# A change to a kernel

A Trainium2 kernel in raw Bass for eight cores. Each change is traced through the code before it is run; then its result is given, and at the end why.

## The inputs

From the reference program:

~~~python
D_MODEL = 2048
BATCH = 4
SEQ = 2048
DEPTH = 2
DEC_BATCH = 128
DEC_SEQ = 1
PAST_LEN = 16384
PAGE_SIZE = 128
N_MIXERS = 2
CHUNK = 128
E_A = D_MODEL
H_A = 8
DH_A = E_A // H_A
E_B = D_MODEL
CONV_K = 3
D_FF = ((8 * D_MODEL // 3 + 255) // 256) * 256
D_PLE = 256
N_A = (DEPTH + 1) // 2
N_B = DEPTH // 2
EPS = 1e-6
kernel_name = "hybrid_gmlp_shortconv_macaron_decode_step"
def setup_inputs(seed: int = 0) -> dict:
    key = jax.random.key(seed)
    ks = iter(jax.random.split(key, 40))
    def nrm(shape, scale):
        return jax.random.normal(next(ks), shape, jnp.float32) * scale
    def gain(shape):
        return 1.0 + 0.05 * jax.random.normal(next(ks), shape, jnp.float32)
    return {
        "x_prompt": nrm((BATCH, SEQ, D_MODEL), 1.0),
        "x_sample": nrm((DEC_BATCH, DEC_SEQ, D_MODEL), 1.0),
        "state_conv": nrm((N_B, DEC_BATCH, CONV_K - 1, E_B), 1.0),
        "p_prompt": nrm((DEPTH, BATCH, SEQ, D_PLE), 1.0),
        "p_sample": nrm((DEPTH, DEC_BATCH, DEC_SEQ, D_PLE), 1.0),
        "ffn1_norm": gain((DEPTH, D_MODEL)),
        "ffn1_w_gate": nrm((DEPTH, D_MODEL, D_FF), D_MODEL ** -0.5),
        "ffn1_w_up": nrm((DEPTH, D_MODEL, D_FF), D_MODEL ** -0.5),
        "ffn1_w_down": nrm((DEPTH, D_FF, D_MODEL), D_FF ** -0.5),
        "mix_norm": gain((DEPTH, D_MODEL)),
        "a_w_in": nrm((N_A, D_MODEL, 2 * E_A), D_MODEL ** -0.5),
        "a_ln_g": gain((N_A, E_A)),
        "a_ln_b": nrm((N_A, E_A), 0.02),
        "a_w_s": nrm((N_A, H_A, CHUNK, CHUNK), CHUNK ** -0.5),
        "a_b_s": 1.0 + nrm((N_A, H_A, CHUNK), 0.1),
        "a_w_out": nrm((N_A, E_A, D_MODEL), E_A ** -0.5),
        "c_w_in": nrm((N_B, D_MODEL, 3 * E_B), D_MODEL ** -0.5),
        "c_w_conv": nrm((N_B, CONV_K, E_B), CONV_K ** -0.5),
        "c_w_out": nrm((N_B, E_B, D_MODEL), E_B ** -0.5),
        "ffn2_norm": gain((DEPTH, D_MODEL)),
        "ffn2_w_gate": nrm((DEPTH, D_MODEL, D_FF), D_MODEL ** -0.5),
        "ffn2_w_up": nrm((DEPTH, D_MODEL, D_FF), D_MODEL ** -0.5),
        "ffn2_w_down": nrm((DEPTH, D_FF, D_MODEL), D_FF ** -0.5),
        "ple_norm": gain((DEPTH, D_MODEL)),
        "ple_w_gate": nrm((DEPTH, D_MODEL, D_MODEL), D_MODEL ** -0.5),
        "ple_w_proj": nrm((DEPTH, D_PLE, D_MODEL), D_PLE ** -0.5),
        "final_norm": gain((D_MODEL,)),
    }
~~~

## The kernel

This version passes the check below. Parts that the changes do not touch are left out, as marked.

~~~python
import contextlib
import numpy as np
import concourse.bass as bass
import concourse.mybir as mybir
from concourse.bass_utils import run_bass_kernel_spmd
F32 = mybir.dt.float32
BF16 = mybir.dt.bfloat16
F16 = mybir.dt.float16
AF = mybir.ActivationFunctionType
ALU = mybir.AluOpType
D = 2048
DFF = 5632
NCH = 16
NF = 44
DPLE = 256
NMAIN = 1024
NEXT = 2
NSAMP = 16
C_EXT = NMAIN
C_SAMP = NMAIN + NEXT
NTOK = C_SAMP + NSAMP
TH = 1044
NH = TH // 2
NS = NH // 2
TT = [(0, 348), (348, 348), (696, 348)]
GROUPS = [(0, 512), (512, 512), (1024, TH - 1024)]
PIECES = [(0, 8), (8, 16), (16, 24), (24, 34), (34, 44)]
KP = 8
MAXJ = 5
SMAX = 64.0
EPS = 1e-6
N_CORES = 8
SCRATCH = 4096
PAGE = 32
NPAGE = 229376 // PAGE
G_FFN1, G_MIX, G_FFN2, G_PLE = 0, 2, 4, 6
G_LNG, G_LNB, G_WC = 8, 9, 10
G_FIN = 13
G_W0 = 14
NGRP = 15
def span_of(ap):
    t = ap.tensor
    size = 2 if t.dtype in (BF16, F16) else 4
    pitch = ap.ap[0][0]
    at = ap.offset % pitch
    dims = [(s, n) for s, n in ap.ap[1:] if n > 1]
    starts = [at]
    while len(dims) > 1 and len(starts) * dims[0][1] <= 128:
        s, n = dims.pop(0)
        starts = [a + s * i for a in starts for i in range(n)]
    reach = sum(s * (n - 1) for s, n in dims) + 1
    if t.name.startswith("ps"):
        return [(NPAGE + a // 512, NPAGE + (a + reach - 1) // 512 + 1) for a in starts]
    base = t.manual_sbuf_range[0]
    return [((base + a * size) // PAGE, (base + (a + reach) * size - 1) // PAGE + 1) for a in starts]
class Sync:
# ... lines 57 to 69 left out
    def _sem(self, key, name):
        if key not in self.sems:
            self.sems[key] = self.es.enter_context(self.nc.semaphore(name))
# ... lines 73 to 77 left out
    def _learn(self, eng, k, v):
        kn = self.known[eng]
        if kn.get(k, 0) < v:
            kn[k] = v
        for k2, v2 in self.seen[k].get(v, {}).items():
            if kn.get(k2, 0) < v2:
                kn[k2] = v2
# ... lines 85 to 115 left out
    def _spans(aps):
        return [s for ap in aps for s in span_of(ap)]
    def op(self, eng, reads, writes, emit):
        rs, ws = self._spans(reads), self._spans(writes)
        self._waits(eng, rs, ws)
        inst = emit()
        self.cnt[eng] += 1
        inst.then_inc(self.sems[eng], 1)
        self._record(eng, self.cnt[eng], eng, rs, ws)
    def dma(self, queue, reads, writes, semkey, emit):
        rs, ws = self._spans(reads), self._spans(writes)
        self._sem(semkey, "s_" + "_".join(str(k) for k in semkey))
        self._waits(queue, rs, ws)
        inst = emit()
        self.cnt[semkey] += 16
        inst.then_inc(self.sems[semkey], 16)
        self._record(semkey, self.cnt[semkey], queue, rs, ws)
        self.dma_events[semkey] = self.cnt[semkey]
    def finish(self):
        deps = {e: self.cnt[e] for e in ("pe", "act", "dve", "pool") if self.cnt[e] > 0}
        deps.update(self.dma_events)
        self._wait_all("sp", deps)
def build_program():
    nc = bass.Bass("TRN2", target_bir_lowering=False, dynamic_dma_scratch_size=SCRATCH)
    def din(name, shape):
        return nc.dram_tensor(name, list(shape), F32, kind="ExternalInput").ap()
    def dout(name, shape):
        return nc.dram_tensor(name, list(shape), F32, kind="ExternalOutput").ap()
# ... lines 144 to 169 left out
    def place(size):
        a = at[0]
        at[0] = a + (size + 31) // 32 * 32
        assert at[0] <= nc.sbuf_usable_end, at[0]
        return a
    names = {}
    def view(name, shape, dt, off):
        names[name] = names.get(name, 0) + 1
        return nc.alloc_sbuf_tensor_at("%s_v%d" % (name, names[name]), [128] + list(shape), dt, offset=off)
    def new(name, shape, dt):
        size = (2 if dt in (BF16, F16) else 4)
        for n in shape:
            size *= n
        return view(name, shape, dt, place(size))
# ... lines 184 to 192 left out
    XB = 7 * KP * NH * 2
    HB = 7 * MAXJ * NH * 2
    XNB = NCH * TH * 2
    VB = (TH * 4 + 31) // 32 * 32
    HV = (NH * 4 + 31) // 32 * 32
    ARENA_SIZE = XB + XNB + VB
    AR = place(ARENA_SIZE)
    W0 = place(36864)
    RAW = {0: W0, 1: W0 + 20480, 2: W0 + 28672}
    NEW = {1: W0 + 8192, 0: W0 + 14336}
    SLOT = [W0, W0 + 4096, W0 + 8192]
    MI = place(0)
    MISC_SIZE = nc.sbuf_usable_end - MI
    rstdF = view("rstdF", [TH], F32, MI)
    sF = view("sF", [TH], F32, MI + VB)
    NT = 5
    tbuf = [view("tb", [NH], F32, MI + 2 * VB + i * HV) for i in range(NT)]
    b12 = view("b12", [NH], F16, MI + 2 * VB + NT * HV)
    sgr = view("sgr", [2, TH], F16, MI + VB)
    SQC = (MI + MISC_SIZE - VB) // 32 * 32
    s2 = view("s2", [TH], F32, SQC)
    assert 2 * VB + NT * HV + NH * 2 <= MISC_SIZE
    assert 2 * VB + NT * HV + HV <= MISC_SIZE, (MISC_SIZE, 2 * VB + NT * HV + HV, VB, HV)
    sqs_ffn = [view("sqt", [TH], BF16, MI + 2 * VB + (NT - 1 + i) * HV) for i in range(2)]
    sqs_std = [view("sqt", [TH], BF16, MI + 2 * VB + i * HV) for i in range(2)]
    acc_ffn = view("acc", [TH], F32, MI + VB)
    acc_std = view("acc", [TH], F32, W0 + 20480)
    acc_ple = view("acc", [TH], F32, W0 + 28672)
    def x_ops(off):
        return view("xop", [7, KP, NH], F16, AR + off)
    def h_ops(off):
        return view("hop", [7, MAXJ, NH], F16, AR + off)
    plan = []
    def plan_std(name, l, k0, nk, c0):
        plan.append(("std", name, l, k0, nk, c0))
    def plan_ffn(nm, l):
# ... lines 229 to 234 left out
    def plan_ple(l):
        for d in range(NCH):
            plan_std("ple_g", l, 0, 16, d * 128)
            plan_std("ple_p", l, 0, 2, d * 128)
# ... lines 239 to 256 left out
    with contextlib.ExitStack() as es:
        S = Sync(nc, es)
        E = es.enter_context
        ps = E(nc.psum_tensor("ps", [128, 8, 512], F32))
        psb = ps[:].bitcast(BF16)
        def bank(b, n=512, p=128):
            return ps[0:p, b, 0:n]
        PA, PB, S0, S1 = [0, 1, 2], [3, 4, 5], 6, 7
        def gcol(g, c):
            return colt[:, g * 16 + c:g * 16 + c + 1]
        def tt(eng, out, a, b, op):
            e = S.engs[eng]
            S.op(eng, [a, b], [out], lambda: e.tensor_tensor(out=out, in0=a, in1=b, op=op))
        def stt(eng, out, a, scalar, b, op0, op1, more=()):
            e = S.engs[eng]
            S.op(eng, [a, b, *more], [out], lambda: e.scalar_tensor_tensor(
                out=out, in0=a, scalar=scalar, in1=b, op0=op0, op1=op1))
        def tsc(eng, out, a, scalar, op, more=()):
            e = S.engs[eng]
            S.op(eng, [a, *more], [out], lambda: e.tensor_scalar(out=out, in0=a, scalar1=scalar, scalar2=None, op0=op))
        def act(out, a, func, more=(), **kw):
            S.op("act", [a, *more], [out], lambda: nc.scalar.activation(out=out, in_=a, func=func, **kw))
        def load(key, out, src, **kw):
            S.dma("sp", [], [out], key, lambda: nc.sync.dma_start(out=out, in_=src, **kw))
        def store(key, dst, a):
            S.dma("sp", [a], [], key, lambda: nc.sync.dma_start(out=dst, in_=a))
        load(("cst", 0), colt[:], cols)
        for t, v in ((ones_f, 1.0), (ones_b, 1.0), (mean_f, 1.0 / D), (mean_b, 1.0 / D), (mean_q, 4.0 / D)):
            S.op("dve", [], [t[:]], lambda t=t, v=v: nc.vector.memset(t[:], v))
        wst = {"issued": 0, "used": 0, "nstd": 0, "nffn": 0}
        place_of = {}
        owner = np.full(NPAGE, -1, np.int32)
        def own(ap, i):
            return all((owner[a:b] == i).all() for a, b in span_of(ap))
        def wissue():
            i = wst["issued"]
            ent = plan[i]
            if ent[0] == "std":
                _, name, l, k0, nk, c0 = ent
                if plan[i - 1][0] == "ffn":
                    wst["nstd"] = 0
                s = wst["nstd"] % 3
                wst["nstd"] += 1
                t = view("wsl", [16, 128], BF16, SLOT[s])
                src = wd[name][l].rearrange("(k p) c -> p k c", p=128)[:, k0:k0 + nk, c0:c0 + 128]
                dst, key = t[:, 0:nk, :], ("wl", s)
            else:
                _, nm, kind, l, nk, j = ent
                first = i == 0 or plan[i - 1][0] == "std"
                if first:
                    wst["nffn"] = 0
                n = wst["nffn"]
                wst["nffn"] += 1
                s = (2, 0, 1)[n % 3]
                t = view("raw", [4, nk, 128], F16, RAW[s])
                if kind == "d":
                    f0, d = j
                    src = bass.AP(wd[nm, "d", l].tensor, f0 * 128 * D + d * nk * 512 * 128, [[nk * 512, 128], [1, nk * 512]])
                else:
                    src = wd[nm, kind, l][j]
                dst, key = t[:].rearrange("p a k c -> p (a k c)"), ("wr", s)
            S.dma("pool", [], [dst], key, lambda: nc.gpsimd.dma_start(out=dst, in_=src))
            for a, b in span_of(dst):
                owner[a:b] = i
            place_of[i] = t
            wst["issued"] += 1
        def wpump(upto):
            while wst["issued"] < min(len(plan), upto + 1):
                i = wst["issued"]
                if i > 0 and plan[wst["used"]][0] != plan[i][0] and not (plan[i][0] == "ffn" and plan[i - 1][0] == "std"):
                    return
                wissue()
        def wget(*ent):
            i = wst["used"]
            assert plan[i] == ent, (i, plan[i], ent)
            wpump(i + 2)
            wst["used"] += 1
            t = place_of.pop(i)
            assert own(t[:, 0:ent[4], :], i)
            return t
        def mm_group(ws, nk, rhs, pset, tile_major=False, split_last=False):
            def run(ks, tis):
                def emit():
                    last = None
                    for k in ks:
                        for ti in tis:
                            t0, tn = TT[ti]
                            last = nc.tensor.matmul(ps[:, pset[ti], 0:tn], lhsT=ws[:, k, :], rhs=rhs[:, k, t0:t0 + tn],
                                                    start=(k == 0), stop=(k == nk - 1))
                    return last
                S.op("pe", [ws[:, ks[0]:ks[-1] + 1, :]] + [rhs[:, k, TT[ti][0]:TT[ti][0] + TT[ti][1]] for k in ks for ti in tis],
                     [ps[:, pset[ti], 0:TT[ti][1]] for ti in tis], emit)
            if tile_major:
                for ti in range(3):
                    run(list(range(nk - 1)), [ti])
                    run([nk - 1], [ti])
            elif split_last:
                run(list(range(nk - 1)), [0, 1, 2])
                run([nk - 1], [0, 1, 2])
            else:
                run(list(range(nk)), [0, 1, 2])
        def evac3(fn):
            for ti, (t0, tn) in enumerate(TT):
                fn(ti, t0, tn)
        nst = {"spec": None, "acc": None}
        def norm_sq(c):
            sq = sqs_std[c % 2]
            act(sq[:, 0:1024], h[:, c, 0:1024], AF.Square)
            act(sq3[:, c, :], h[:, c, 1024:TH], AF.Square)
        def norm_mm(c, lhs=None, banks=(S0, S1), c0=0, c1=NCH - 1):
            sq = sqs_std[c % 2]
            lhs = mean_b if lhs is None else lhs
            for b, t0 in zip(banks, (0, 512)):
                S.op("pe", [sq[:, t0:t0 + 512], lhs[:]], [bank(b)], lambda b=b, t0=t0: nc.tensor.matmul(
                    bank(b), lhsT=lhs[:], rhs=sq[:, t0:t0 + 512], start=(c == c0), stop=(c == c1)))
        def norm_mm3(b, lhs, n):
            def emit3():
                last = None
                for c in range(n):
                    last = nc.tensor.matmul(ps[:, b, 0:TH - 1024], lhsT=lhs[:], rhs=sq3[:, c, :], start=(c == 0),
                                            stop=(c == n - 1))
                return last
            S.op("pe", [sq3[:, 0:n, :], lhs[:]], [bank(b, TH - 1024)], emit3)
        def acc_sq(c):
            if c == 0:
                act(nst["acc"][:], h[:, c, :], AF.Square)
                return
            sq = sqs_std[c % 2]
            act(sq[:], h[:, c, :], AF.Square)
            tt("dve", nst["acc"][:], sq[:], nst["acc"][:], ALU.add)
        def make_xn(c, eng="act"):
            kind, g, dst = nst["spec"]
            if eng == "act":
                act(dst[:, c, :], h[:, c, :], AF.Copy, more=[gcol(g, c)], scale=gcol(g, c))
            else:
                tsc(eng, dst[:, c, :], h[:, c, :], gcol(g, c), ALU.mult, more=[gcol(g, c)])
        def make_xt(i):
            kind, g, xo = nst["spec"]
            c0, c1 = 2 * i, 2 * i + 1
            tmp = view("xt12", [NH], F16, XT12 + (i % 2) * HV)
            def hs(out, c, n):
                stt("dve", out, h[:, c, n * NH:(n + 1) * NH], gcol(g, c), sF[:, n * NH:(n + 1) * NH], ALU.mult, ALU.mult,
                    more=[gcol(g, c)])
            hs(xo[:, 0, i, :], c0, 0)
            hs(xo[:, 1, i, :], c1, 0)
            hs(tmp[:], c0, 1)
            tt("dve", xo[:, 4, i, :], tmp[:], xo[:, 0, i, :], ALU.subtract)
            hs(xo[:, 2, i, :], c1, 1)
            tt("dve", xo[:, 5, i, :], xo[:, 2, i, :], xo[:, 4, i, :], ALU.subtract)
            tt("dve", xo[:, 6, i, :], xo[:, 2, i, :], tmp[:], ALU.subtract)
            tt("dve", xo[:, 3, i, :], xo[:, 1, i, :], xo[:, 5, i, :], ALU.subtract)
        XT12 = MI + 2 * VB + 2 * HV
        assert XT12 + 2 * HV <= SQC
        def h_next(d):
            if nst["spec"][0] == "std":
                make_xn(d)
            elif nst["spec"][0] == "ffn" and d % 2 == 1:
                make_xt(d // 2)
        def root(r, t, parts, eps):
            for a, sl in parts:
                act(r[:, sl], a, AF.Ln, bias=eps)
            act(r[:], r[:], AF.Exp, scale=-0.5)
            act(t[:], r[:], AF.Square, scale=0.5 ** 0.5)
            act(r[:], r[:], AF.Copy, scale=-1.0)
        def newton(v):
            stt("dve", rstdF[:], v[:], -1.5, rstdF[:], ALU.add, ALU.mult)
        def norm_finish(mode):
            kind = nst["spec"][0]
            if mode == "acc":
                for b, (t0, tn) in zip((S0, S1, 5), GROUPS):
                    S.op("pe", [nst["acc"][:, t0:t0 + tn], mean_f[:]], [bank(b, tn)], lambda b=b, t0=t0, tn=tn: nc.tensor.matmul(
                        bank(b, tn), lhsT=mean_f[:], rhs=nst["acc"][:, t0:t0 + tn], start=True, stop=True))
            else:
                norm_mm(NCH - 1)
                norm_mm3(5, mean_b, NCH)
            parts = [(bank(b, tn), slice(t0, t0 + tn)) for b, (t0, tn) in zip((S0, S1, 5), GROUPS)]
            if kind == "ffn":
                for pb, sl in parts:
                    stt("dve", sF[:, sl], pb, EPS, s2[:, sl], ALU.add, ALU.mult)
                root(rstdF, s2, [(sF[:], slice(0, TH))], 0.0)
                tt("dve", sF[:], sF[:], s2[:], ALU.mult)
                newton(sF)
            else:
                root(rstdF, sF, parts, EPS)
                for pb, sl in parts:
                    stt("dve", sF[:, sl], pb, EPS, sF[:, sl], ALU.add, ALU.mult)
                newton(sF)
            if kind == "std":
                tsc("dve", sF[:], rstdF[:], SMAX, ALU.min)
                act(s2[:], sF[:], AF.Square)
            nst["spec"] = None
        def h_add3(d, pset):
            evac3(lambda ti, t0, tn: tt("dve", h[:, d, t0:t0 + tn], bank(pset[ti], tn), h[:, d, t0:t0 + tn], ALU.add))
        def out_proj(name, rhs):
            nst["acc"] = acc_std
            for d in range(NCH):
                ws = wget("std", name, 0, 0, 16, d * 128)
                pset = PA if d % 2 == 0 else PB
                mm_group(ws, 16, rhs, pset)
                h_add3(d, pset)
                if d == NCH - 1:
                    ffn_begin()
                h_next(d)
                acc_sq(d)
            norm_finish("acc")
        fst = {"t": 0, "nt": NT, "ready": False}
        def tnew():
            t = tbuf[fst["t"] % fst["nt"]]
            fst["t"] += 1
            return t
        def halves(t):
            return t[:].rearrange("p (a b) -> p a b", a=2)
        def slot_ap(s):
            return ps[:, 2 * s:2 * s + 2, 0:NS]
        def h2(ap):
            return ap.rearrange("p (a b) -> p a b", a=2)
        def product(lhs, rhs, s, nk, start, ks=None, each=False):
            ks = list(range(nk)) if ks is None else ks
            def emit(sub):
                last = None
                for k in sub:
                    for a in range(2):
                        last = nc.tensor.matmul(ps[:, 2 * s + a, 0:NS], lhsT=lhs[:, k, :], rhs=rhs[:, k, a * NS:(a + 1) * NS],
                                                start=(start and k == 0), stop=(k == nk - 1),
                                                skip_group_check=not start)
                return last
            for sub in ([[k] for k in ks] if each else [ks]):
                S.op("pe", [lhs[:, sub[0]:sub[-1] + 1, :], rhs[:, sub[0]:sub[-1] + 1, :]], [slot_ap(s)],
                     lambda sub=sub: emit(sub))
        def flush():
            run("defer")
        def ffn_begin():
            fst.update(free=[0, 1, 2, 3], prev=None, defer=[], late=[], late_act=[], n=0, nw={}, prep=[], nt=NT, ready=True)
            i = wst["used"]
            wpump(i)
            prep_weights(i)
            prep_step(4)
        def prep_weights(i):
            nk = plan[i][4]
            raw = place_of[i]
            assert own(raw[:], i)
            nw = view("nw", [3, KP, 128], F16, NEW[fst["n"] % 2])
            fst["n"] += 1
            fl = lambda ap: ap.rearrange("p k c -> p (k c)")
            a11, a12, a21, a22 = (fl(raw[:, q]) for q in range(4))
            s1, s2, s4 = (fl(nw[:, q, 0:nk]) for q in range(3))
            fst["prep"] = [lambda: tt("dve", s1, a21, a22, ALU.add),
                           lambda: tt("dve", s2, s1, a11, ALU.subtract),
                           lambda: tt("dve", s4, a12, s2, ALU.subtract),
                           lambda: tt("dve", a21, a11, a21, ALU.subtract)]
            fst["nw"][i] = nw
        def prep_step(n=1):
            for _ in range(min(n, len(fst["prep"]))):
                fst["prep"].pop(0)()
        def run(name):
            q, fst[name] = fst[name], []
            for f in q:
                f()
        def unit(ent, rhs, evac, early=None, first=False, joint=False):
# ... lines 516 to 520 left out
            L = {1: raw[:, 0], 2: raw[:, 1], 7: raw[:, 2], 4: raw[:, 3], 5: nw[:, 0], 6: nw[:, 1], 3: nw[:, 2]}
            R = {1: rhs[:, 0], 2: rhs[:, 1], 3: rhs[:, 2], 4: rhs[:, 3], 5: rhs[:, 4], 6: rhs[:, 5], 7: rhs[:, 6]}
            prev = fst["prev"]
            X, Y, W = (fst["free"].pop(0) for _ in range(3))
            def copy(t, s):
                act(halves(t), slot_ap(s), AF.Copy)
            def tell(q, t):
                if early is not None:
                    early(q, t)
            t1 = None
            if first or joint:
                t1, t5 = tnew(), tnew()
                for ks in ([[k] for k in range(nk)] if first else [list(range(nk - 1)), [nk - 1]]):
                    for n, s in ((1, X), (5, Y), (2, W)):
                        product(L[n], R[n], s, nk, True, ks=ks)
                        if n == 5 and prev is not None:
                            prev()
# ... lines 538 to 548 left out
                tell(3, t5)
                prev()
            wst["used"] += 1
            wpump(i + 2)
            tU = tnew()
            product(L[6], R[6], X, nk, False)
            copy(tU, X)
# ... lines 556 to 559 left out
            if i + 1 < len(plan) and plan[i + 1][0] == "ffn":
                prep_weights(i + 1)
            evac(0, t1, slot_ap(W))
            fst["free"].append(W)
            prep_step()
            product(L[3], R[3], Y, nk, False)
            evac(1, tU, slot_ap(Y))
            fst["free"].append(Y)
            prep_step()
            product(L[7], R[7], X, nk, False)
            evac(3, t5, slot_ap(X))
            prep_step(2)
            def last_product():
                product(L[4], R[4], X, nk, False)
                evac(2, None, slot_ap(X))
                fst["free"].append(X)
            fst["prev"] = last_product
            place_of.pop(i)
        def ffn(nm, l, xo, ho):
            assert fst["ready"]
            fst["ready"] = False
            quarter = [(0, 0), (0, 1), (1, 0), (1, 1)]
            def rn(ni):
                return rstdF[:, ni * NH:(ni + 1) * NH]
            def evac_gate(q, t, psl):
                mi, ni = quarter[q]
                if t is None:
                    t = tnew()
                    tt("dve", halves(t), psl, h2(rn(ni)), ALU.mult)
                    flush()
                else:
                    tt("dve", halves(t), psl, halves(t), ALU.add)
                    flush()
                    tt("dve", t[:], t[:], rn(ni), ALU.mult)
                act(t[:], t[:], AF.Silu)
                fst["defer"].append(lambda: stt("dve", sgr[:, mi, ni * NH:(ni + 1) * NH], t[:], 0.5, rn(ni), ALU.mult, ALU.mult))
            def evac_up(jj):
                def evac(q, t, psl):
                    mi, ni = quarter[q]
                    dst = {0: ho[:, 0, jj, :], 1: b12[:], 2: ho[:, 1, jj, :], 3: ho[:, 2, jj, :]}[q]
                    sg = sgr[:, mi, ni * NH:(ni + 1) * NH]
                    if t is None:
                        flush()
                        tt("dve", h2(dst), psl, h2(sg), ALU.mult)
                    else:
                        tt("dve", halves(t), psl, halves(t), ALU.add)
                        flush()
                        tt("dve", dst, t[:], sg, ALU.mult)
                    if q == 1:
                        tt("dve", ho[:, 4, jj, :], b12[:], ho[:, 0, jj, :], ALU.subtract)
                    elif q == 3:
                        tt("dve", ho[:, 5, jj, :], ho[:, 2, jj, :], ho[:, 4, jj, :], ALU.subtract)
                        tt("dve", ho[:, 6, jj, :], ho[:, 2, jj, :], b12[:], ALU.subtract)
                    elif q == 2:
                        tt("dve", ho[:, 3, jj, :], ho[:, 1, jj, :], ho[:, 5, jj, :], ALU.subtract)
                return evac
            def hq(d2, q):
                mi, ni = quarter[q]
                return h[:, 2 * d2 + mi, ni * NH:(ni + 1) * NH]
            def early_down(d2):
                def early(q, t):
                    tt("pool" if q == 3 else "dve", hq(d2, q), t[:], hq(d2, q), ALU.add)
                return early
            def acc_pair(d2):
                a, b = sqs_ffn
                if d2 == 0:
                    tt("dve", acc_ffn[:], a[:], b[:], ALU.add)
                else:
                    tt("dve", a[:], a[:], b[:], ALU.add)
                    tt("dve", acc_ffn[:], a[:], acc_ffn[:], ALU.add)
            def evac_down(d2, final):
                def evac(q, t, psl):
                    hh = hq(d2, q)
                    tt("dve", h2(hh), psl, h2(hh), ALU.add)
                    if not final:
                        return
                    if q == 1:
                        run("late")
                        done(2 * d2)
                    elif q == 2:
                        fst["late_act"].append(lambda: done(2 * d2 + 1))
                        fst["late"].append(lambda: acc_pair(d2))
                def done(d):
                    act(sqs_ffn[d % 2][:], h[:, d, :], AF.Square)
                    h_next(d)
                return evac
            start = True
            for f0, f1 in PIECES:
# ... lines 648 to 652 left out
                for d2 in range(NCH // 2):
                    if d2 == 0:
                        flush()
                        if final:
                            nst["acc"] = acc_ffn
                    if d2 == 1 and final:
                        fst["nt"] = NT - 1
                    unit(("ffn", nm, "d", l, (f1 - f0) // 2, (f0, d2)), ho, evac_down(d2, final), early=early_down(d2),
                         joint=(d2 == 0))
            fst["prev"]()
            fst["prev"] = None
            run("late_act")
            run("late")
            norm_finish("acc")
        def ple(l, xn, pT, mode):
            nst["acc"] = acc_ple
            sig = [view("sig", [TH], F32, NEW[0] + i * VB) for i in range(2)]
            tmp = view("pletmp", [TH], F32, NEW[0] + 2 * VB)
            for d in range(NCH):
                ws = wget("std", "ple_g", l, 0, 16, d * 128)
                mm_group(ws, 16, xn, PA, tile_major=True)
                if d > 0 and mode == "pe":
                    norm_mm(d - 1)
                sb = sig[d % 2]
                evac3(lambda ti, t0, tn: tt("dve", sb[:, t0:t0 + tn], bank(PA[ti], tn), rstdF[:, t0:t0 + tn], ALU.mult))
                act(sb[:], sb[:], AF.Sigmoid)
                ws = wget("std", "ple_p", l, 0, 2, d * 128)
                mm_group(ws, 2, pT, PB)
                evac3(lambda ti, t0, tn: tt("dve", tmp[:, t0:t0 + tn], bank(PB[ti], tn), sb[:, t0:t0 + tn], ALU.mult))
                tt("dve", h[:, d, :], tmp[:], h[:, d, :], ALU.add)
                if d == NCH - 1 and l == 0:
                    ffn_begin()
                h_next(d)
                if mode == "pe":
                    norm_sq(d)
                else:
                    acc_sq(d)
            norm_finish(mode)
        def gmlp_setup(step, wmT, bias2, wsn, bsb, ident_f, tri_f):
            if step == 0:
                load(("g", 0), wsn[:].rearrange("p h t -> p (h t)"), wst_in)
                load(("g", 1), bsb[:].rearrange("p h t -> p (h t)"), bass.AP(a_b_s.tensor, 0, [[0, 128], [1, 8 * 128]]))
                load(("cst", 1), ident_f[:], identd)
                load(("cst", 2), tri_f[:], trid)
            elif step == 2:
                S.op("dve", [ident_f[:]], [ident_b[:]], lambda: nc.vector.tensor_copy(out=ident_b[:], in_=ident_f[:]))
                for hh in range(8):
                    tt("dve", wmT[:, hh, :], wsn[:, hh, :], tri_f[:], ALU.mult)
            elif step == 3:
                def emit():
                    last = None
                    for hh in range(8):
                        last = nc.tensor.matmul(ps[:, (S0, S1)[hh // 4], (hh % 4) * 128:(hh % 4 + 1) * 128], lhsT=ones_b[:],
                                                rhs=wmT[:, hh, :], start=True, stop=True)
                    return last
                S.op("pe", [wmT[:], ones_b[:]], [bank(S0), bank(S1)], emit)
                for c in range(NCH):
                    hh = c // 2
                    stt("dve", bias2[:, c, :], ps[:, (S0, S1)[hh // 4], (hh % 4) * 128:(hh % 4 + 1) * 128], gcol(G_LNB, c),
                        bsb[:, hh, :], ALU.mult, ALU.add, more=[gcol(G_LNB, c)])
        def gmlp(xn, buf2, off):
# ... lines 714 to 739 left out
            for c in range(NCH):
                ws = wget("std", "a_in", 0, 0, 16, D + c * 128)
                pset = PA if c % 2 == 0 else PB
                mm_group(ws, 16, xn, pset, tile_major=(c == 0))
                pmb = ug[c % 2]
                evac3(lambda ti, t0, tn: tt("dve", pmb[:, t0:t0 + tn], bank(pset[ti], tn), rstdF[:, t0:t0 + tn], ALU.mult))
                act(buf2[:, c, 0:C_SAMP], pmb[:, 0:C_SAMP], AF.Gelu_apprx_tanh)
# ... lines 747 to 751 left out
            def chunk_n(j):
                return 128 if j < 8 else NEXT
# ... lines 754 to 756 left out
                def emit_tr():
                    last = None
                    for c in range(NCH):
                        last = nc.tensor.transpose(out=pv[c // 8][0:n, (c % 8) * 128:(c % 8 + 1) * 128],
                                                   in_=buf2[:, c, c0:c0 + n], identity=ident_b[:])
                    return last
# ... lines 763 to 799 left out
            def emit_sst():
                last = None
                for c in range(NCH):
                    last = nc.tensor.matmul(ps[:, S0, 0:32], lhsT=ones_f[:], rhs=vsf[:, c, :], start=(c == 0),
                                            stop=(c == NCH - 1))
                return last
# ... lines 806 to 827 left out
        def sconv(xn, buf2, off):
            g = [off]
            def ct(name, shape):
                t = view(name, shape, F32, AR + g[0])
                size = 4
                for n in shape:
                    size *= n
                g[0] += (size + 31) // 32 * 32
                return t
# ... lines 837 to 841 left out
            stT = ct("stT", [32, 16])
            assert g[0] <= ARENA_SIZE, g[0]
            load(("st", 0), stT[:].rearrange("p a b -> p (a b)"), stin)
            tt("dve", rstd2[:], rstdF[:], rstdF[:], ALU.mult)
            for i in range(2):
                S.op("dve", [], [cib[i][:, 0:2]], lambda: nc.vector.memset(cib[i][:, 0:2], 0.0))
            S.op("dve", [], [coe[:, NTOK:TH]], lambda: nc.vector.memset(coe[:, NTOK:TH], 0.0))
            S.dma("sp", [], [], ("o", "ncs0"), lambda: nc.sync.dma_start(out=ncs_out, in_=stc[:, 1, :]))
            for c in range(NCH):
                w0, w1, w2 = gcol(G_WC, c), gcol(G_WC + 1, c), gcol(G_WC + 2, c)
                PX, PY = (PA, PB) if c % 2 == 0 else (PB, PA)
                ws = wget("std", "c_in", 0, 0, 16, D + c * 128)
                mm_group(ws, 16, xn, PX, tile_major=(c == 0))
                evac3(lambda ti, t0, tn: tt("dve", cgs[:, t0:t0 + tn], bank(PX[ti], tn), rstd2[:, t0:t0 + tn], ALU.mult))
                ws = wget("std", "c_in", 0, 0, 16, 2 * D + c * 128)
                mm_group(ws, 16, xn, PY)
                cb = cib[c % 2]
                def ev(ti, t0, tn):
                    nm = min(t0 + tn, C_SAMP) - t0
                    tt("dve", cb[:, 2 + t0:2 + t0 + nm], bank(PY[ti], nm), cgs[:, t0:t0 + nm], ALU.mult)
                    if nm < tn:
                        tt("dve", cit[:, c, 2:18], ps[:, PY[ti], nm:nm + NSAMP], cgs[:, C_SAMP:NTOK], ALU.mult)
# ... lines 864 to 903 left out
                make_xt(c // 2)
            if c == 7:
                ffn_begin()
        norm_finish("pe")
        def load_p(l, off):
            t = view("pT", [2, TH], BF16, AR + off)
            S.dma("pool", [], [t[:]], ("p", l), lambda: nc.gpsimd.dma_start(out=t[:].rearrange("p a n -> p (a n)"), in_=pin[l]))
            return t
        def xn_at(off):
            return view("xn", [NCH, TH], BF16, AR + off)
        def buf_at(off):
            return view("buf", [NCH, TH], BF16, AR + off)
        xn = xn_at(0)
# ... lines 917 to 922 left out
        xn = xn_at(0)
# ... lines 924 to 929 left out
        xn = xn_at(off)
# ... lines 931 to 936 left out
        xn = xn_at(off)
# ... lines 938 to 940 left out
        nst["spec"] = ("fin", G_FIN, None)
        ple(1, xn, pT, "acc")
        assert wst["used"] == len(plan)
        yo = [view("yo", [TH], F32, AR + i * VB) for i in range(16)]
        for c in range(2, NCH, 3):
            act(yo[c][:], h[:, c, :], AF.Copy, more=[gcol(G_FIN, c)], scale=gcol(G_FIN, c))
        for c in range(NCH):
# ... lines 948 to 954 left out
_CACHE = {}
def _get_program():
    if "nc" not in _CACHE:
        _CACHE["nc"] = build_program()
    return _CACHE["nc"]
def pair_blocks(w):
    k, m = w.shape
    a = w.reshape(k // 256, 2, 128, m // 256, 2, 128)
    return np.ascontiguousarray(a.transpose(3, 2, 4, 1, 0, 5)).reshape(m // 256, 128, -1)
def down_blocks(w):
    return np.concatenate([pair_blocks(w[f0 * 128:f1 * 128]).reshape(-1) for f0, f1 in PIECES])
def kernel(x_prompt, x_sample, state_conv, p_prompt, p_sample,
# ... lines 967 to 973 left out
    def colform(v):
        return f(v).reshape(16, 128).T
# ... lines 976 to 986 left out
    groups[G_W0] = np.tile(np.concatenate([f(a_w_s)[0, :, 0, 0], f(a_b_s)[0, :, 0]]), (128, 1))
# ... lines 988 to 1045 left out
~~~

## The check

Each version is built for the chip and then run in the instruction-level simulator with its race detector on. The run must end, and the outputs must be finite and agree with the reference within bounds. A version can fail by a data race, a semaphore race, a deadlock, NaN or inf, wrong values, a read of memory that it has not written, or a refusal by the build. The simulator fills memory that was never written with NaN and refuses most reads of bytes that still belong to an earlier tile. The race detector takes semaphore waits and drains, with what follows from them, as order. Queue order serves between TensorE's matmuls and transposes, except in the row-tile case below; on another engine it does not order a compute instruction's write after an earlier compute instruction's read, whatever the distance. It also counts as data races, when nothing orders them, two engines on one PSUM bank and 32-partition quadrant, reads included; two matmuls from different row tiles of one tiling mode into one bank and quadrant; and two Pool instructions in which different Q7 cores both read or both write the same 16 partitions, the cores being counted from each operand's start partition. A wait on an engine's compute instruction covers its earlier compute instructions. Most reads of SBUF or PSUM bytes last written under another tensor's name are refused, padding included.

## Change 1, to the kernel above

~~~diff
--- before.py
+++ after.py
@@ -213,8 +213,9 @@
     s2 = view("s2", [TH], F32, SQC)
     assert 2 * VB + NT * HV + NH * 2 <= MISC_SIZE
     assert 2 * VB + NT * HV + HV <= MISC_SIZE, (MISC_SIZE, 2 * VB + NT * HV + HV, VB, HV)
-    sqs_ffn = [view("sqt", [TH], BF16, MI + 2 * VB + (NT - 1 + i) * HV) for i in range(2)]
+    sqs_ffn = [view("sqt", [TH], BF16, MI + 2 * VB + (NT - 2 + i) * HV) for i in range(3)]
     sqs_std = [view("sqt", [TH], BF16, MI + 2 * VB + i * HV) for i in range(2)]
+    sq_last = view("sqt", [TH], BF16, W0 + 20480)
     acc_ffn = view("acc", [TH], F32, MI + VB)
     acc_std = view("acc", [TH], F32, W0 + 20480)
     acc_ple = view("acc", [TH], F32, W0 + 28672)
@@ -283,27 +284,39 @@
         load(("cst", 0), colt[:], cols)
         for t, v in ((ones_f, 1.0), (ones_b, 1.0), (mean_f, 1.0 / D), (mean_b, 1.0 / D), (mean_q, 4.0 / D)):
             S.op("dve", [], [t[:]], lambda t=t, v=v: nc.vector.memset(t[:], v))
-        wst = {"issued": 0, "used": 0, "nstd": 0, "nffn": 0}
+        wst = {"issued": 0, "used": 0, "nstd": 0, "nple": 0, "nffn": 0}
         place_of = {}
         owner = np.full(NPAGE, -1, np.int32)
         def own(ap, i):
             return all((owner[a:b] == i).all() for a, b in span_of(ap))
-        def wissue():
-            i = wst["issued"]
+        def wissue(early=None):
+            i = wst["issued"] if early is None else early
             ent = plan[i]
+            if i in place_of:
+                wst["issued"] += 1
+                return
             if ent[0] == "std":
                 _, name, l, k0, nk, c0 = ent
                 if plan[i - 1][0] == "ffn":
-                    wst["nstd"] = 0
-                s = wst["nstd"] % 3
-                wst["nstd"] += 1
-                t = view("wsl", [16, 128], BF16, SLOT[s])
+                    n = 0
+                    for e in plan[i:]:
+                        if e[0] == "ffn":
+                            break
+                        n += e[4] == 16
+                    wst["nstd"] = -n % 3
+                if nk == 16:
+                    s = wst["nstd"] % 3
+                    wst["nstd"] += 1
+                    t = view("wsl", [16, 128], BF16, SLOT[s])
+                else:
+                    s = 3 + wst["nple"] % 4
+                    wst["nple"] += 1
+                    t = view("wsl", [2, 128], BF16, W0 + 12288 + (s - 3) * 512)
                 src = wd[name][l].rearrange("(k p) c -> p k c", p=128)[:, k0:k0 + nk, c0:c0 + 128]
                 dst, key = t[:, 0:nk, :], ("wl", s)
             else:
                 _, nm, kind, l, nk, j = ent
-                first = i == 0 or plan[i - 1][0] == "std"
-                if first:
+                if i == 0 or plan[i - 1][0] == "std":
                     wst["nffn"] = 0
                 n = wst["nffn"]
                 wst["nffn"] += 1
@@ -319,7 +332,8 @@
             for a, b in span_of(dst):
                 owner[a:b] = i
             place_of[i] = t
-            wst["issued"] += 1
+            if early is None:
+                wst["issued"] += 1
         def wpump(upto):
             while wst["issued"] < min(len(plan), upto + 1):
                 i = wst["issued"]
@@ -328,13 +342,15 @@
                 wissue()
         def wget(*ent):
             i = wst["used"]
+            if i + 4 < len(plan) and plan[i + 4][0] == "ffn" and plan[i + 3][0] == "std":
+                wissue(i + 4)
             assert plan[i] == ent, (i, plan[i], ent)
             wpump(i + 2)
             wst["used"] += 1
             t = place_of.pop(i)
             assert own(t[:, 0:ent[4], :], i)
             return t
-        def mm_group(ws, nk, rhs, pset, tile_major=False, split_last=False):
+        def mm_group(ws, nk, rhs, pset, tile_major=False, mid=None):
             def run(ks, tis):
                 def emit():
                     last = None
@@ -350,9 +366,11 @@
                 for ti in range(3):
                     run(list(range(nk - 1)), [ti])
                     run([nk - 1], [ti])
-            elif split_last:
-                run(list(range(nk - 1)), [0, 1, 2])
-                run([nk - 1], [0, 1, 2])
+            elif mid is not None:
+                run(list(range(nk - 4)), [0, 1, 2])
+                mid()
+                for k in range(nk - 4, nk):
+                    run([k], [0, 1, 2])
             else:
                 run(list(range(nk)), [0, 1, 2])
         def evac3(fn):
@@ -360,11 +378,11 @@
                 fn(ti, t0, tn)
         nst = {"spec": None, "acc": None}
         def norm_sq(c):
-            sq = sqs_std[c % 2]
+            sq = sq_last if c == NCH - 1 else sqs_std[c % 2]
             act(sq[:, 0:1024], h[:, c, 0:1024], AF.Square)
             act(sq3[:, c, :], h[:, c, 1024:TH], AF.Square)
         def norm_mm(c, lhs=None, banks=(S0, S1), c0=0, c1=NCH - 1):
-            sq = sqs_std[c % 2]
+            sq = sq_last if c == NCH - 1 else sqs_std[c % 2]
             lhs = mean_b if lhs is None else lhs
             for b, t0 in zip(banks, (0, 512)):
                 S.op("pe", [sq[:, t0:t0 + 512], lhs[:]], [bank(b)], lambda b=b, t0=t0: nc.tensor.matmul(
@@ -412,16 +430,8 @@
                 make_xn(d)
             elif nst["spec"][0] == "ffn" and d % 2 == 1:
                 make_xt(d // 2)
-        def root(r, t, parts, eps):
-            for a, sl in parts:
-                act(r[:, sl], a, AF.Ln, bias=eps)
-            act(r[:], r[:], AF.Exp, scale=-0.5)
-            act(t[:], r[:], AF.Square, scale=0.5 ** 0.5)
-            act(r[:], r[:], AF.Copy, scale=-1.0)
-        def newton(v):
-            stt("dve", rstdF[:], v[:], -1.5, rstdF[:], ALU.add, ALU.mult)
-        def norm_finish(mode):
-            kind = nst["spec"][0]
+        def norm_sums():
+            kind, mode = nst["pend"]
             if mode == "acc":
                 for b, (t0, tn) in zip((S0, S1, 5), GROUPS):
                     S.op("pe", [nst["acc"][:, t0:t0 + tn], mean_f[:]], [bank(b, tn)], lambda b=b, t0=t0, tn=tn: nc.tensor.matmul(
@@ -429,22 +439,28 @@
             else:
                 norm_mm(NCH - 1)
                 norm_mm3(5, mean_b, NCH)
-            parts = [(bank(b, tn), slice(t0, t0 + tn)) for b, (t0, tn) in zip((S0, S1, 5), GROUPS)]
-            if kind == "ffn":
-                for pb, sl in parts:
-                    stt("dve", sF[:, sl], pb, EPS, s2[:, sl], ALU.add, ALU.mult)
-                root(rstdF, s2, [(sF[:], slice(0, TH))], 0.0)
-                tt("dve", sF[:], sF[:], s2[:], ALU.mult)
-                newton(sF)
-            else:
-                root(rstdF, sF, parts, EPS)
-                for pb, sl in parts:
-                    stt("dve", sF[:, sl], pb, EPS, sF[:, sl], ALU.add, ALU.mult)
-                newton(sF)
+            for b, (t0, tn) in zip((S0, S1, 5), GROUPS):
+                sl = slice(t0, t0 + tn)
+                if kind == "ffn":
+                    stt("dve", sF[:, sl], bank(b, tn), EPS, s2[:, sl], ALU.add, ALU.mult)
+                else:
+                    tsc("dve", sF[:, sl], bank(b, tn), EPS, ALU.add)
+            t = acc_std if kind == "ffn" else s2
+            act(rstdF[:], sF[:], AF.Ln)
+            act(rstdF[:], rstdF[:], AF.Exp, scale=-0.5)
+            act(t[:], rstdF[:], AF.Square, scale=0.5 ** 0.5)
+            act(rstdF[:], rstdF[:], AF.Copy, scale=-1.0)
+        def norm_root():
+            kind, mode = nst["pend"]
+            t = acc_std if kind == "ffn" else s2
+            tt("dve", sF[:], sF[:], t[:], ALU.mult)
+            stt("dve", rstdF[:], sF[:], -1.5, rstdF[:], ALU.add, ALU.mult)
             if kind == "std":
                 tsc("dve", sF[:], rstdF[:], SMAX, ALU.min)
                 act(s2[:], sF[:], AF.Square)
-            nst["spec"] = None
+        def norm_all():
+            norm_sums()
+            norm_root()
         def h_add3(d, pset):
             evac3(lambda ti, t0, tn: tt("dve", h[:, d, t0:t0 + tn], bank(pset[ti], tn), h[:, d, t0:t0 + tn], ALU.add))
         def out_proj(name, rhs):
@@ -453,12 +469,12 @@
                 ws = wget("std", name, 0, 0, 16, d * 128)
                 pset = PA if d % 2 == 0 else PB
                 mm_group(ws, 16, rhs, pset)
-                h_add3(d, pset)
                 if d == NCH - 1:
                     ffn_begin()
+                h_add3(d, pset)
                 h_next(d)
                 acc_sq(d)
-            norm_finish("acc")
+            nst["pend"] = ("ffn", "acc")
         fst = {"t": 0, "nt": NT, "ready": False}
         def tnew():
             t = tbuf[fst["t"] % fst["nt"]]
@@ -486,9 +502,10 @@
         def flush():
             run("defer")
         def ffn_begin():
-            fst.update(free=[0, 1, 2, 3], prev=None, defer=[], late=[], late_act=[], n=0, nw={}, prep=[], nt=NT, ready=True)
+            fst.update(t=0, free=[0, 1, 2, 3], prev=None, defer=[], late=[], late_act=[], held=[], hold=False, n=0, nw={},
+                       prep=[], nt=NT, ready=True)
             i = wst["used"]
-            wpump(i)
+            assert i in place_of
             prep_weights(i)
             prep_step(4)
         def prep_weights(i):
@@ -521,6 +538,9 @@
             L = {1: raw[:, 0], 2: raw[:, 1], 7: raw[:, 2], 4: raw[:, 3], 5: nw[:, 0], 6: nw[:, 1], 3: nw[:, 2]}
             R = {1: rhs[:, 0], 2: rhs[:, 1], 3: rhs[:, 2], 4: rhs[:, 3], 5: rhs[:, 4], 6: rhs[:, 5], 7: rhs[:, 6]}
             prev = fst["prev"]
+            if first:
+                wpump(i + 1)
+                fst["hold"] = True
             X, Y, W = (fst["free"].pop(0) for _ in range(3))
             def copy(t, s):
                 act(halves(t), slot_ap(s), AF.Copy)
@@ -531,7 +551,7 @@
             if first or joint:
                 t1, t5 = tnew(), tnew()
                 for ks in ([[k] for k in range(nk)] if first else [list(range(nk - 1)), [nk - 1]]):
-                    for n, s in ((1, X), (5, Y), (2, W)):
+                    for n, s in ((1, X), (2, W), (5, Y)) if first else ((1, X), (5, Y), (2, W)):
                         product(L[n], R[n], s, nk, True, ks=ks)
                         if n == 5 and prev is not None:
                             prev()
@@ -549,7 +569,8 @@
                 tell(3, t5)
                 prev()
             wst["used"] += 1
-            wpump(i + 2)
+            if not first:
+                wpump(i + 2)
             tU = tnew()
             product(L[6], R[6], X, nk, False)
             copy(tU, X)
@@ -560,6 +581,8 @@
             if i + 1 < len(plan) and plan[i + 1][0] == "ffn":
                 prep_weights(i + 1)
             evac(0, t1, slot_ap(W))
+            if first:
+                norm_sums()
             fst["free"].append(W)
             prep_step()
             product(L[3], R[3], Y, nk, False)
@@ -569,6 +592,12 @@
             product(L[7], R[7], X, nk, False)
             evac(3, t5, slot_ap(X))
             prep_step(2)
+            run("late")
+            if first:
+                norm_root()
+                fst["hold"] = False
+                run("held")
+                wpump(i + 2)
             def last_product():
                 product(L[4], R[4], X, nk, False)
                 evac(2, None, slot_ap(X))
@@ -583,16 +612,22 @@
                 return rstdF[:, ni * NH:(ni + 1) * NH]
             def evac_gate(q, t, psl):
                 mi, ni = quarter[q]
+                def rest():
+                    act(t[:], t[:], AF.Silu)
+                    fst["defer"].append(lambda: stt("dve", sgr[:, mi, ni * NH:(ni + 1) * NH], t[:], 0.5, rn(ni), ALU.mult,
+                                                    ALU.mult))
                 if t is None:
                     t = tnew()
                     tt("dve", halves(t), psl, h2(rn(ni)), ALU.mult)
                     flush()
                 else:
                     tt("dve", halves(t), psl, halves(t), ALU.add)
+                    if fst["hold"]:
+                        fst["held"].append(lambda: (tt("dve", t[:], t[:], rn(ni), ALU.mult), rest()))
+                        return
                     flush()
                     tt("dve", t[:], t[:], rn(ni), ALU.mult)
-                act(t[:], t[:], AF.Silu)
-                fst["defer"].append(lambda: stt("dve", sgr[:, mi, ni * NH:(ni + 1) * NH], t[:], 0.5, rn(ni), ALU.mult, ALU.mult))
+                rest()
             def evac_up(jj):
                 def evac(q, t, psl):
                     mi, ni = quarter[q]
@@ -621,7 +656,7 @@
                     tt("pool" if q == 3 else "dve", hq(d2, q), t[:], hq(d2, q), ALU.add)
                 return early
             def acc_pair(d2):
-                a, b = sqs_ffn
+                a, b = sqs_ffn[2 * d2 % 3], sqs_ffn[(2 * d2 + 1) % 3]
                 if d2 == 0:
                     tt("dve", acc_ffn[:], a[:], b[:], ALU.add)
                 else:
@@ -634,13 +669,12 @@
                     if not final:
                         return
                     if q == 1:
-                        run("late")
                         done(2 * d2)
                     elif q == 2:
                         fst["late_act"].append(lambda: done(2 * d2 + 1))
                         fst["late"].append(lambda: acc_pair(d2))
                 def done(d):
-                    act(sqs_ffn[d % 2][:], h[:, d, :], AF.Square)
+                    act(sqs_ffn[d % 3][:], h[:, d, :], AF.Square)
                     h_next(d)
                 return evac
             start = True
@@ -655,22 +689,20 @@
                         flush()
                         if final:
                             nst["acc"] = acc_ffn
-                    if d2 == 1 and final:
-                        fst["nt"] = NT - 1
+                            fst["nt"] = NT - 2
                     unit(("ffn", nm, "d", l, (f1 - f0) // 2, (f0, d2)), ho, evac_down(d2, final), early=early_down(d2),
                          joint=(d2 == 0))
             fst["prev"]()
             fst["prev"] = None
             run("late_act")
             run("late")
-            norm_finish("acc")
+            nst["pend"] = ("std", "acc")
         def ple(l, xn, pT, mode):
-            nst["acc"] = acc_ple
             sig = [view("sig", [TH], F32, NEW[0] + i * VB) for i in range(2)]
             tmp = view("pletmp", [TH], F32, NEW[0] + 2 * VB)
             for d in range(NCH):
                 ws = wget("std", "ple_g", l, 0, 16, d * 128)
-                mm_group(ws, 16, xn, PA, tile_major=True)
+                mm_group(ws, 16, xn, PA, tile_major=d > 0, mid=norm_all if d == 0 else None)
                 if d > 0 and mode == "pe":
                     norm_mm(d - 1)
                 sb = sig[d % 2]
@@ -678,6 +710,7 @@
                 act(sb[:], sb[:], AF.Sigmoid)
                 ws = wget("std", "ple_p", l, 0, 2, d * 128)
                 mm_group(ws, 2, pT, PB)
+                nst["acc"] = acc_ple
                 evac3(lambda ti, t0, tn: tt("dve", tmp[:, t0:t0 + tn], bank(PB[ti], tn), sb[:, t0:t0 + tn], ALU.mult))
                 tt("dve", h[:, d, :], tmp[:], h[:, d, :], ALU.add)
                 if d == NCH - 1 and l == 0:
@@ -687,7 +720,7 @@
                     norm_sq(d)
                 else:
                     acc_sq(d)
-            norm_finish(mode)
+            nst["pend"] = ("ffn", mode)
         def gmlp_setup(step, wmT, bias2, wsn, bsb, ident_f, tri_f):
             if step == 0:
                 load(("g", 0), wsn[:].rearrange("p h t -> p (h t)"), wst_in)
@@ -740,7 +773,7 @@
             for c in range(NCH):
                 ws = wget("std", "a_in", 0, 0, 16, D + c * 128)
                 pset = PA if c % 2 == 0 else PB
-                mm_group(ws, 16, xn, pset, tile_major=(c == 0))
+                mm_group(ws, 16, xn, pset, tile_major=(c == 1), mid=norm_all if c == 0 else None)
                 pmb = ug[c % 2]
                 evac3(lambda ti, t0, tn: tt("dve", pmb[:, t0:t0 + tn], bank(pset[ti], tn), rstdF[:, t0:t0 + tn], ALU.mult))
                 act(buf2[:, c, 0:C_SAMP], pmb[:, 0:C_SAMP], AF.Gelu_apprx_tanh)
@@ -842,7 +875,6 @@
             stT = ct("stT", [32, 16])
             assert g[0] <= ARENA_SIZE, g[0]
             load(("st", 0), stT[:].rearrange("p a b -> p (a b)"), stin)
-            tt("dve", rstd2[:], rstdF[:], rstdF[:], ALU.mult)
             for i in range(2):
                 S.op("dve", [], [cib[i][:, 0:2]], lambda: nc.vector.memset(cib[i][:, 0:2], 0.0))
             S.op("dve", [], [coe[:, NTOK:TH]], lambda: nc.vector.memset(coe[:, NTOK:TH], 0.0))
@@ -851,10 +883,12 @@
                 w0, w1, w2 = gcol(G_WC, c), gcol(G_WC + 1, c), gcol(G_WC + 2, c)
                 PX, PY = (PA, PB) if c % 2 == 0 else (PB, PA)
                 ws = wget("std", "c_in", 0, 0, 16, D + c * 128)
-                mm_group(ws, 16, xn, PX, tile_major=(c == 0))
+                mm_group(ws, 16, xn, PX, mid=norm_all if c == 0 else None)
+                if c == 0:
+                    tt("dve", rstd2[:], rstdF[:], rstdF[:], ALU.mult)
                 evac3(lambda ti, t0, tn: tt("dve", cgs[:, t0:t0 + tn], bank(PX[ti], tn), rstd2[:, t0:t0 + tn], ALU.mult))
                 ws = wget("std", "c_in", 0, 0, 16, 2 * D + c * 128)
-                mm_group(ws, 16, xn, PY)
+                mm_group(ws, 16, xn, PY, tile_major=(c == 0))
                 cb = cib[c % 2]
                 def ev(ti, t0, tn):
                     nm = min(t0 + tn, C_SAMP) - t0
@@ -904,7 +938,7 @@
                 make_xt(c // 2)
             if c == 7:
                 ffn_begin()
-        norm_finish("pe")
+        nst["pend"] = ("ffn", "pe")
         def load_p(l, off):
             t = view("pT", [2, TH], BF16, AR + off)
             S.dma("pool", [], [t[:]], ("p", l), lambda: nc.gpsimd.dma_start(out=t[:].rearrange("p a n -> p (a n)"), in_=pin[l]))
@@ -941,6 +975,8 @@
         nst["spec"] = ("fin", G_FIN, None)
         ple(1, xn, pT, "acc")
         assert wst["used"] == len(plan)
+        nst["pend"] = ("fin", "acc")
+        norm_all()
         yo = [view("yo", [TH], F32, AR + i * VB) for i in range(16)]
         for c in range(2, NCH, 3):
             act(yo[c][:], h[:, c, :], AF.Copy, more=[gcol(G_FIN, c)], scale=gcol(G_FIN, c))
~~~

### Trace

**Step 1. Hunks in order.**
- Views: `sqs_ffn` becomes three buffers at 3, 4 and 5 HV. `sq_last` is new at W0+20480.
- `wst` gains `nple`. `wissue` takes `early`. `nstd` starts at `-n % 3`. Entries with nk=2 get four 512-byte slots at W0+12288.
- `wget` issues entry i+4 early when it opens an ffn run.
- `mm_group` loses `split_last` and gains `mid`.
- `norm_sq` and `norm_mm` use `sq_last` for chunk 15.
- `root`, `newton` and `norm_finish` are replaced by `norm_sums`, `norm_root` and `norm_all`, driven by `nst["pend"]`.
- `out_proj` calls `ffn_begin` before `h_add3`. `ffn_begin` resets t and asserts `i in place_of`.
- `unit`: when first, it pumps i+1, holds, reorders products and runs the norm inside. `run("late")` moves to its end.
- `evac_gate` can hold. `acc_pair` and `done` index mod 3. `nt` is NT-2 from d2=0.
- `ple`, `gmlp` and `sconv` pass `mid=norm_all`. The tail sets `pend` to fin.

**Step 2. `sqs_ffn` mod 3.** In unit d2+1 the chain is `prev()`, giving late_act `done(2*d2+1)` and late `acc_pair(d2)`. Then `evac(1)` squares chunk 2·d2+2.
- For d2=0 the pair is buffers 0 and 1, and the new square goes to buffer 2. `acc_pair(0)` follows at `run("late")`, before chunk 3 reuses buffer 0.
- For d2=3 the pair is buffers 0 and 1 (6%3, 7%3), and chunk 8 goes to 2.
- For d2=7 the late lists run after the loop.

The bytes are tbuf[3], tbuf[4] and the b12 area. `nt`=3 keeps tnew on 0 to 2, and three live tiles (t1, t5, tU) suffice. The place where late_act runs is left out.

**Step 3. Norm inside the first unit.** X, Y, W are slots 0, 1, 2, so banks 0-1, 2-3 and 4-5. `norm_sums` uses banks 6, 7 and 5. Bank 5 belongs to W, and `evac(0, t1, slot_ap(W))` is emitted first; `S.op` records that read before the bank 5 matmul. Banks 6 and 7 are slot 3, which goes unused until a later unit. No conflict.

Does s2 survive until `norm_sums`? `t=0` makes t1, t5, tU the tbufs 0, 1, 2, which end at 3 HV past MI+2VB. `assert XT12 + 2 * HV <= SQC` puts s2 at or beyond 4 HV. It survives.

Is sF overwritten by sgr, which shares MI+VB? The sgr writes come from `rest()`, and the `rest()` calls of the three gate evacuations are held until after `norm_root`. That closes it.

**Step 4. `sq_last` and `acc_std` at W0+20480, which is RAW[1].** The ffn run places entries at RAW[2], RAW[0], RAW[1]. The third is issued by the `wpump(i + 2)` after `norm_root`. In `ple`, sig[1] covers W0+18528 to 22720; it is read for d=15 before `norm_sq(15)` writes there. Start-up pumping is left out, and so are any start-up uses of `root`.

**Step 5. Early ffn weight.** In `ple` the trigger is the wget of `ple_g` at d=14. The entry goes to RAW[2], W0+28672 to 36864. sig and tmp end at W0+14336+3·4192 = W0+26912. In `out_proj` `acc_std` ends at W0+24656. Later `wissue` finds the entry in `place_of` and only counts it. The placement is sound.

**Step 6. `mid=norm_all`.** With nk=16, k=0..11 run, then the norm on banks 6, 7, 5, then k=12..15 one at a time in banks 0 to 2. `acc_ffn` shares bytes with sF, but all three matmuls are emitted before the sF writes, so the tracked hazard orders them. `nst["acc"] = acc_ple` now follows the d=0 norm, as it must.

**Step 7. Slots at the start of a std run.** Previously the run began with nstd=0. Now `wst["nstd"] = -n % 3`, with n the number of nk=16 entries in the run. For `ple`, n=16 and -16 % 3 = 2, so the first weight goes to SLOT[2], W0+8192 to W0+12288. The next entry, `ple_p`, goes to W0+12288. Are these bytes free when the load is issued?

When is it issued? In the last unit i of an ffn, `wst["used"] += 1` makes used = i+1, a std entry. Then `wpump(i + 2)` runs, since this unit is not first. issued is i+1, because unit i-1's pump returned there on the kind test. Now `plan[wst["used"]][0]` is "std", equal to plan[i+1]'s kind, so nothing returns. Both i+1 and i+2 are issued here, inside the last ffn unit.

**Step 8. What the last unit still reads.** Gate and up have 5632/256 = 22 blocks each, 44 units. Down has 5 pieces times 8, 40 units. The total is 84. `plan_ffn` is left out, but the block shapes and the `unit` call for down fix these counts. `prep_weights` advances `fst["n"]` once per unit from 0, so the last unit, index 83, has its nw in `NEW[1]` = W0+8192. The raw is (2, 0, 1)[83 % 3] = RAW[1], clear of the slots.

nw is [3, 8, 128] F16, 2048 bytes per plane, and the last piece has nk=5. L[5] is at W0+8192, L[6] at W0+10240 to 11520, and L[3] at W0+12288 to 13568.

After the pump the code emits `product(L[6], R[6], X, nk, False)` and later `product(L[3], R[3], Y, nk, False)`. Both read nw.

**Step 9. Does anything hold the load back?** `S.dma` waits only for accesses already recorded, and the L[6] and L[3] products are recorded after it. They wait for the DMAs instead, since their read spans overlap those writes. `own` is checked on raw and on std slots, never on nw. So the order is firm: the PE reads W0+10240 after the wsl tensor has been written over it. The bytes belong to another tensor name, and such a read is refused.

With the old start at slots 0 and 1 the loads covered W0 to W0+8192, which stops where NEW[1] begins.

**Step 10. Which runs hit it.** If the gMLP run has 48 entries of nk=16, -48 % 3 = 0 and SLOT[0], SLOT[1] are safe; part of it is left out. `ple` after an ffn has exactly 16, which is fixed by the printed `plan_ple`, so the end of layer 0's second ffn fails at the latest.

**Step 11. Weighing.** The overwrite of live nw planes in the last ffn unit before `ple` is certain on every schedule, because the semaphores order it. There is no race to report and the numbers need not be reached. Lesser doubts are start-up lines out of sight (the new assert, users of `root`). The forecast is a refused read of nw bytes that hold a wsl weight.

Verdict before the run: it reads memory that it has not written, or goes out of bounds (chance of passing: 6 in 100).

### Result

The version read memory that it had not written, or went out of bounds.

~~~text
RuntimeError: Attempt to read data for sbuf tensor nw_v168_26955 (id: 468) accessed memory that's potentially conflicting with
  - wsl_v49_27046 (line 178, 
~~~

## Trying a fix

Steps 7 to 9 found this: `nw_v168` is unit 83 of the second 84-unit run, `wsl_v49` likely the first `ple_g` weight; the message is cut after line 178. The std loads must be issued after the `L[3]` product, leaving the `-n % 3` rotation intact.

~~~diff
--- before.py
+++ after.py
@@ -570,5 +570,5 @@
                 prev()
             wst["used"] += 1
-            if not first:
+            if not first and plan[i + 1][0] == "ffn":
                 wpump(i + 2)
             tU = tnew()
@@ -587,4 +587,6 @@
             prep_step()
             product(L[3], R[3], Y, nk, False)
+            if plan[i + 1][0] != "ffn":
+                wpump(i + 2)
             evac(1, tU, slot_ap(Y))
             fst["free"].append(Y)
~~~

The `L[3]` product is the last reader of nw, so a load recorded after it waits for the PE before writing `SLOT[2]` or the `ple_p` slots. This covers every ffn end, including the likely same slip before `sconv`. No later Pool work in the last unit can block behind the wait, and no space changes. The remaining risk is a hidden fault in the "pe" norm after layer 0's `ple`, which the failing run never reached. Chance of passing: 83 in 100.

The patched version passed the check.

The run confirms, in the simulator and not on a chip, that loads issued after the `L[3]` product cure the fault and that the check finds no second one behind it, the "pe" norm included. "must be issued after the `L[3]` product" is too strong: slots clear of `NEW[1]` would serve too. Before `ple`, the `ple_g` load ends where the `L[3]` plane begins, so it waits for the `L[6]` product; the `ple_p` load waits for `L[3]`. Before gMLP, if its first slots are clear as in step 10, the later place in the code adds no wait, provided that `_waits`, left out, looks only at recorded accesses to the same bytes.

## Why change 1 failed

The deciding rule is the check's: most reads of bytes last written under another tensor's name are refused, this one among them. Before the change the first two std loads, `ple_p` included, took the first two slots in turn, so their early issue was harmless. Nothing else guarded `nw`. A chip, not run, would be harmed: the code loads `ple_g` and `ple_p` weights over live `nw` planes before the matmuls that use them.

The trace in hindsight. The forecast before the run was right. Steps 7 to 9 decided it; step 10 named the ffn that the message confirms.

Two ends count padding. Step 4: "sig[1] covers W0+18528 to 22720"; TH*4 is 4176, so it ends at W0+22704. Step 5: "sig and tmp end at" W0+26912; `tmp` ends at W0+26896. Neither changes a conclusion. Step 9's old range is filled only where both loads have nk=16; before `ple` the second load wrote 512 bytes and ended at W0+4608, and the conclusion stands.

Step 9's firm order leans on `_waits`, left out, and step 10's 48 on `gmlp`, partly left out; `wsl_v49` fits 48. The start-up doubts of steps 4 and 11 are settled for the simulator by the patched version, which keeps change 1 and moves only the issue of the std loads.

To carry over. When a change moves the destination of a load onto bytes that the previous phase uses as scratch, find where that load is issued and list what that phase still reads after that point, including derived planes that the ownership assert does not cover.
